# A change to a kernel

A Trainium2 kernel in raw Bass. Each change is traced through the code before it is run; then its result is given, and at the end why.

## The inputs

From the reference program:

~~~python
D_MODEL = 1024
BATCH = 1
SEQ = 1024
DEPTH = 1
GRID_W = 64
NORM_EPS = 1e-6
NEG_INF = -1e30
HY_D = D_MODEL // 4
HY_EMB = 33
HY_BANDS = (HY_EMB - 1) // 2
HY_FFN = 64
HY_MIN_DECAY = math.log(1e-2) / 1.5
HY_MAX_DECAY = math.log(1e-2) / 0.3
RW_N = 64
RW_D = D_MODEL // 2
RW_H = RW_D // RW_N
RW_W_LORA = 64
RW_A_LORA = 64
RW_G_LORA = 128
RW_GN_EPS = 64e-5
NA_HD = 64
NA_D = D_MODEL // 4
NA_H = NA_D // NA_HD
NA_KR = 8
NA_KC = 16
MIX_D = HY_D + RW_D + NA_D
IN_SIZES = (3 * HY_D, 3 * RW_D, RW_G_LORA, 2 * RW_W_LORA, 2 * RW_A_LORA, 3 * NA_D)
IN_D = sum(IN_SIZES)
MOE_GROUPS = 4
MOE_PER_GROUP = 8
MOE_EXPERTS = MOE_GROUPS * MOE_PER_GROUP
MOE_TOPK = 2
MOE_FF = 512
MOE_BLOCK = 256
kernel_name = 'hybrid_hyena_rwkv7_natten_hmoe_encoder'
~~~

The reference program's inputs, by name, type and shape:

~~~text
x: float32 [1, 1024, 1024]
norm1_g: float32 [1, 1024]
w_in: float32 [1, 1024, 3456]
hy_conv_w: float32 [1, 3, 768]
hy_conv_b: float32 [1, 768]
hy_w1: float32 [1, 33, 64]
hy_b1: float32 [1, 64]
hy_w2: float32 [1, 64, 64]
hy_b2: float32 [1, 64]
hy_w3: float32 [1, 64, 64]
hy_b3: float32 [1, 64]
hy_wout: float32 [1, 64, 512]
hy_freq: float32 [1, 64]
hy_skip: float32 [1, 256]
rw_mu: float32 [1, 3, 2, 512]
rw_w0: float32 [1, 2, 512]
rw_w2: float32 [1, 2, 64, 512]
rw_a0: float32 [1, 2, 512]
rw_a2: float32 [1, 2, 64, 512]
rw_kk: float32 [1, 512]
rw_ka: float32 [1, 512]
rw_rk: float32 [1, 8, 64]
rw_g2: float32 [1, 128, 512]
rw_ln_w: float32 [1, 512]
rw_ln_b: float32 [1, 512]
na_rpb: float32 [1, 4, 15, 31]
w_out: float32 [1, 1024, 1024]
norm2_g: float32 [1, 1024]
moe_wg: float32 [1, 1024, 4]
moe_bg: float32 [1, 4]
moe_we: float32 [1, 1024, 32]
moe_be: float32 [1, 32]
moe_w1: float32 [1, 32, 1024, 512]
moe_w3: float32 [1, 32, 1024, 512]
moe_w2: float32 [1, 32, 512, 1024]
norm_f_g: float32 [1024]
~~~

## The kernel

This version passes the check below. Parts that the changes do not touch are left out, as marked.

~~~python
# ... lines 1 to 3 stand in the diff
from concourse import mybir
from contextlib import ExitStack, contextmanager
class Memory:
    pass
F32 = mybir.dt.float32
F32R = mybir.dt.float32r
I32 = mybir.dt.int32
U32 = mybir.dt.uint32
ALU = mybir.AluOpType
# ... lines 13 to 15 left out
P = 128
D = 1024
L = 1024
KD = D // P
NT = L // P
HALF = 512
# ... lines 22 to 31 left out
def bcast(ap, n, at=1):
    shape = list(ap.shape)
    shape.insert(at, n)
    return ap.unsqueeze(at).to_broadcast(shape)
def split_matmul(e, out, lhs, rhs, first, last):
    for n, (a, b) in enumerate(((0, 0), (0, 1), (1, 0))):
        m = e.matmul(out, lhs[a], rhs[b], start=first and n == 0, stop=last and n == 2)
# ... lines 39 to 43 left out
CH = 64
# ... lines 45 to 48 left out
HF = HALF
# ... lines 50 to 56 left out
def front(nc, A, S, sem):
    ctx = ExitStack()
    with ctx:
        sb = lambda n, s, t=F32: ctx.enter_context(nc.sbuf_tensor(n, s, t))
        ps = lambda n, s: ctx.enter_context(nc.psum_tensor(n, s, F32))
# ... lines 62 to 68 left out
        bank = [ps(f"a_b{j}", [P, HALF]) for j in range(8)]
# ... lines 70 to 73 left out
        both = lambda i: max(full(i, 0), full(i, 1))
# ... lines 75 to 129 left out
        with nc.Block() as block:
            @block.sync
            def _(e):
                e.dma_start(S.ident[:, :], A["ident"]).then_inc(g_in, 16)
# ... lines 134 to 178 left out
                for to, of in ((pos, "hy_pos"), (w1, "hy_w1"), (w2, "hy_w2"), (w3, "hy_w3"), (fb, "hy_fb"), (wout, "hy_wout")):
                    e.dma_start(to, A[of]).then_inc(fil_in, 16)
# ... lines 181 to 210 left out
            def _(e):
                def turn_x(t):
# ... lines 213 to 215 left out
                    for k in range(KD):
                        m = e.transpose(tp[t % 2][k // 4][:, k % 4, :], xt[t][:, k * P:(k + 1) * P], S.ident[:, :])
# ... lines 218 to 277 left out
                def spread(u):
                    e.wait_ge(kinv_ready, u + 1)
                    for t in range(4):
                        for h in range(2):
                            m = e.matmul(kinv[h * 64:h * 64 + 64, t * P:(t + 1) * P],
                                         small[:, t, h:h + 1].to_broadcast([P, 64]), S.ident[:, :], start=True, stop=True)
# ... lines 284 to 332 left out
            def _(e):
# ... lines 334 to 345 left out
                def high(i):
                    e.wait_ge(w_in[i % 4], 16 * (i // 4 + 1))
                    if i >= 2:
                        e.wait_ge(p_full, both(i - 2))
                    e.activation(wh[i % 2][:, :, :], raw(i), ACT.Copy).then_inc(w_high, 1)
                def keep(i):
# ... lines 352 to 363 left out
                    else:
# ... lines 365 to 367 left out
                        e.activation(S.proj[:, t, 0:HALF], pp[i % 2][0][:, :], ACT.Copy).then_inc(kept_a, 1)
# ... lines 369 to 420 left out
                def gate_copy(u):
                    e.wait_ge(gate_full, u + 1)
                    e.drain()
                    e.activation(x2[1], gated[:, :], ACT.Copy).then_inc(gate_done, 1)
                def gate_out(u):
# ... lines 426 to 428 left out
                    e.activation(S.proj[:, T_R + p, at:at + HF], gated[:, :], ACT.Copy, scale=pcol(p, C_LNW)).then_inc(gate_free, 1)
# ... lines 430 to 501 left out
            def _(e):
# ... lines 503 to 548 left out
                def filter_taps(t):
# ... lines 550 to 553 left out
                    e.tensor_tensor(fl[b][:, :, :], pf[b][:, :].rearrange("p (d c) -> p d c", d=2),
                                    bcast(window[:, t, :], 2), ALU.mult).then_inc(windowed, 1)
# ... lines 556 to 576 left out
                def shifts(u):
                    p, at = span(u)
                    e.drain()
                    for o, t, c, ready in ((rr, T_R, MU_R, mid_r), (kk, T_K, MU_K, mid_k), (vv[u % 2], T_V, MU_V, mid_v)):
                        u_t = S.proj[:, t + p, :]
                        first, last = (1 if at == 0 else 0), (HF - 1 if at else HF)
# ... lines 583 to 588 left out
                        e.scalar_tensor_tensor(out=o[:, 0:last], in0=u_t[:, at + 1:at + 1 + last], scalar=pcol(p, c + 1),
                                               in1=o[:, 0:last], op0=ALU.mult, op1=ALU.add).then_inc(shifted, 1)
# ... lines 591 to 637 left out
                def products(u):
                    p, at = span(u)
                    e.wait_ge(kinv_full, u + 1)
                    e.scalar_tensor_tensor(out=kn, in0=kk, scalar=pcol(p, C_KK), in1=kinv[:, :], op0=ALU.mult, op1=ALU.mult
                                           ).then_inc(kk_free, 1)
                    e.drain()
                    for d in range(2):
                        e.tensor_tensor(a2[d], a2[d], kn, ALU.mult)
                        e.scalar_tensor_tensor(out=ea2[d], in0=kn, scalar=-1.0, in1=ea2[d], op0=ALU.mult, op1=ALU.mult
                                               ).then_inc(ra_done, 1)
                        e.drain()
                        e.tensor_tensor(a2[d], a2[d], en2[d], ALU.mult).then_inc(b_done, 1)
                        e.drain()
                        e.tensor_tensor(en2[d], en2[d], kd2[d], ALU.mult).then_inc(k_done, 1)
                    e.sem_inc(unit_done, 1)
# ... lines 653 to 720 left out
def mixers(nc, A, S, sem):
    ctx = ExitStack()
    with ctx:
        sb = lambda n, s, t=F32: ctx.enter_context(nc.sbuf_tensor(n, s, t))
        ps = lambda n, s: ctx.enter_context(nc.psum_tensor(n, s, F32))
# ... lines 726 to 733 left out
        x0, zc = S.late[:, 0:2, :], S.late[:, 2:4, :]
# ... lines 735 to 770 left out
        with nc.Block() as block:
            @block.sync
            def _(e):
# ... lines 774 to 791 left out
                e.dma_start(S.level[:, :, :], A["rw_level"]).then_inc(tables_in, 16)
# ... lines 793 to 834 left out
            def _(e):
# ... lines 836 to 855 left out
                def back(n):
# ... lines 857 to 870 left out
                def piece(n):
                    if n < 8 * FH:
                        spectrum(n)
                    else:
                        back(n - 8 * FH)
                def turn_values(s):
                    if s >= 2:
                        e.wait_ge(v_kept, s - 1)
                    for p in range(NPAIR):
                        m = e.transpose(t_ps[s % 2][:, p, :], S.proj[:, T_NV + p, s * HD:s * HD + P], S.ident[:, :])
# ... lines 881 to 897 left out
                for r in range(ROWS):
                    for p in range(NPAIR):
                        e.wait_ge(exps[p], r + 1)
                        for c in range(4):
                            m = e.transpose(t_ps[p][:, c, :], sc[p][:, c * P:(c + 1) * P], S.ident[:, :])
# ... lines 903 to 914 left out
                    for p in range(NPAIR):
                        e.wait_ge(o_kept[p], r + 1)
                        e.transpose(f_ps[p], od[p][:, :], S.ident[:, :]).then_inc(f_full[p], 1)
# ... lines 918 to 921 left out
            def _(e):
# ... lines 923 to 952 left out
                def transform(done, before):
# ... lines 954 to 960 left out
                    for co in range(2 * HY_C):
                        if before < 8 * FH + BACK.index((co, FH - 1)) + 1 <= done:
                            outputs_of(co)
                        if co == 1 and before < 8 * FH + 2 * FH <= done:
                            e.drain()
                            e.tensor_tensor(S.mix[:, 0, :], zc[:, 0, :], x0[:, 0, :], ALU.mult)
# ... lines 967 to 1014 left out
                e.tensor_tensor(S.mix[:, 1, :], zc[:, 1, :], x0[:, 1, :], ALU.mult)
            @block.scalar
            def _(e):
                def odd_sums(done, before):
                    for i in range(FH):
                        if before < 8 * i + 4 <= done:
# ... lines 1021 to 1023 left out
                            e.activation(odd[:, 0, :, :], pk[1], ACT.Copy).then_inc(k_odd, 1)
                        if before < 8 * i + 8 <= done:
                            e.wait_ge(z_full, i + 1)
                            e.activation(odd[:, 1, :, :], pzf[1], ACT.Copy).then_inc(z_odd, 1)
                e.wait_ge(par_in, 16)
                for c in range(HY_C):
                    m = e.activation(zc[:, c, :], zc[:, c, :], ACT.Copy, scale=skip[:, c:c + 1])
                m.then_inc(skipped, 1)
                odd_sums(PRE, 0)
                for r in range(ROWS):
# ... lines 1034 to 1037 left out
                    for p in range(NPAIR):
                        e.wait_ge(p_turned[p], r + 1)
                        e.activation(pt[p][:, :, :], t_ps[p][:, :, :], ACT.Copy).then_inc(p_kept[p], 1)
                    odd_sums(done_by(r - 1), done_by(r - 2))
LEVELS = 6
# ... lines 1043 to 1045 left out
GP = 2
STEPS = TILES // GP
SLOTS = 9
S_AKV, S_A, S_K, S_V, S_B, S_BR, S_BA, S_KR, S_KA = range(SLOTS)
HU = 4
# ... lines 1051 to 1098 left out
def load_operands(e, S, n, paced=False):
# ... lines 1100 to 1106 left out
def rwkv_scan(nc, A, S, sem):
    ctx = ExitStack()
    with ctx:
        sb = lambda n, s, t=F32: ctx.enter_context(nc.sbuf_tensor(n, s, t))
        ps = lambda n, s: ctx.enter_context(nc.psum_tensor(n, s, F32))
        room = lambda t, n: S.proj[:, t:t + n, :].rearrange("p t c -> p (t c)")
        n_rec = GP * 2 * 2 * SLOTS * CH
        op, op_in = [operands(S, j) for j in range(2)], S.op_in
        rec = [room(T_G, 9)[:, j * n_rec:(j + 1) * n_rec].rearrange("p (g h d c) -> p g h d c", g=GP, h=2, d=2)
               for j in range(2)]
        y = room(T_K, 8).rearrange("p (d n c) -> p d n c", d=2, n=TILES)
        mask, level = S.mask, S.level
        eye, eyes = sb("s_eye", [P, CH]), sb("s_eyes", [P, HU, CH])
# ... lines 1120 to 1127 stand in the diff
        mq = sb("s_mq", [P, 2, GP * 2, 2 * CH])
        st = [sb(f"s_st{j}", [P, GP, 2, CH]) for j in range(2)]
        mid = sb("s_mid", [P, GP, 2, CH])
        stat = sb("s_stat", [P, 2, 2, 8])
        lv = [ps(f"s_lv{k}", [P, 2, HALF]) for k in range(GP)]
        wb = [ps(f"s_w{k}", [P, 2, HALF]) for k in range(2)]
        w = [wb[k][:, j, :] for k in range(2) for j in range(2)]
# ... lines 1135 to 1141 stand in the diff
        trb = [t.rearrange("p (s c) -> p s c", s=4) for t in w[2:4]]
        akvb = wb[1][:, :, 0:HU * CH].rearrange("p d (u c) -> p d u c", u=HU)
        yb = [t[:, 0:GP * 2 * CH].rearrange("p (g d c) -> p g d c", g=GP, d=2) for t in w[2:4]]
        nb = [t[:, GP * 2 * CH:HALF].rearrange("p (g d c) -> p g d c", g=GP, d=2) for t in w[2:4]]
        hs = [slice(0, CH), slice(CH, P)]
        slot = lambda j, g, h, d, s: rec[j][:, g, h, d, s * CH:(s + 1) * CH]
        units = [(h, d) for h in range(2) for d in range(2)]
        quarters = ((0, 0), (1, 1), (0, 1), (1, 0))
        eye_ready, eyes_ready = sem("s_eye_ready"), sem("s_eyes_ready")
        op_free = sem("s_op_free")
        g_full, g_kept, turned, tm_kept = sem("s_g_full"), sem("s_g_kept"), sem("s_turned"), sem("s_tm_kept")
        h1_ready, al_ready, t1_kept = sem("s_h1_ready"), sem("s_al_ready"), sem("s_t1_kept")
        x_full, x_kept, th_full, th_kept = sem("s_x_full"), sem("s_x_kept"), sem("s_th_full"), sem("s_th_kept")
# ... lines 1155 to 1161 stand in the diff
        unit_rows = lambda u: (4 + u if u < 4 else NT + u) + 1
        def steps(first, body, last):
            first(0)
            for n in range(STEPS):
                body(n, n - 1 if n else None, n + 1 if n + 1 < STEPS else None)
            last(STEPS - 1)
        with nc.Block() as block:
            @block.sync
            def _(e):
# ... lines 1171 to 1174 left out
                for k in range(KD):
                    if k % 4 == 0:
                        e.wait_ge(summed_c, STEPS - 1 + k // 4)
                    e.dma_start(S.proj[:, WO_T + k, :], A["w_out"][:, k, :]).then_inc(S.wo_in[k // 2], 16)
            @block.tensor
            def _(e):
                mm = e.matmul
                def inverse_applied(m):
                    j = m % 2
                    e.wait_ge(hf_kept, m * 2 + 2)
                    e.wait_ge(akv_kept, m + 1)
                    for g in range(GP):
                        for u, (h, d) in enumerate(units):
                            for c in range(2):
                                r = hs[c ^ d]
                                i = mm(pub[d][hs[c], 2 * g + h, :], hf[r, g, u, :], rec[j][r, g, h, d, 0:2 * CH], start=True, stop=True)
                            if g == GP - 1 and h == 1:
                                i.then_inc(pu_full, 1)
                def outputs_by_v(m):
                    j = m % 2
                    e.wait_ge(akv_kept, min(m + 2, STEPS))
                    for g in range(GP):
                        for h, d in units:
                            for c in hs:
                                mm(yb[h][c, g, d, :], slot(j, g, h, d, S_KR)[c, :], slot(j, g, h, d, S_V)[c, :],
                                   start=(g == 0 and d == 0), stop=False, skip_group_check=True)
                def chunk_maps(m):
                    j = m % 2
                    e.wait_ge(pu_kept, m * 2 + 2)
                    for g in range(GP):
                        for d in range(2):
                            for c, h in quarters:
                                i = mm(mqb[c][hs[h], 2 * g + d, :], pu[hs[c], d, 2 * g + h, CH:2 * CH],
                                       rec[j][hs[c], g, h, d, S_B * CH:(S_BR + 1) * CH], start=True, stop=True)
                    i.then_inc(mq_full, 1)
                def chunk_sums(m):
                    j = m % 2
                    e.wait_ge(by_u, m + 1)
                    for g in range(GP):
                        for d in range(2):
                            for c, h in quarters:
                                r = hs[c]
                                mm(nb[c][hs[h], g, d, :], slot(j, g, h, d, S_B)[r, :], pu[r, d, 2 * g + h, 0:CH],
                                   start=False, stop=False, skip_group_check=True)
                            for c, h in quarters:
                                r = hs[c]
                                i = mm(nb[c][hs[h], g, d, :], slot(j, g, h, d, S_K)[r, :], slot(j, g, h, d, S_V)[r, :],
                                       start=False, stop=False, skip_group_check=True)
                    i.then_inc(summed_c, 1)
                def outputs_by_u(m):
                    j = m % 2
                    for g in range(GP):
                        for h, d in units:
                            for c in hs:
                                i = mm(yb[h][c, g, d, :], slot(j, g, h, d, S_BR)[c, :], pu[c, d, 2 * g + h, 0:CH],
                                       start=False, stop=False, skip_group_check=True)
                    i.then_inc(by_u, 1)
                def states(m, c):
                    if c == 0:
                        e.wait_ge(mq_kept, m + 1)
                        e.wait_ge(summed_c, m + 1)
                    e.wait_ge(c_kept, m * 2 + (c + 1))
                    for g in range(GP):
                        for d in range(2):
                            k = c if d == 0 else 1 - c
                            for h in hs:
                                i = mm(nb[k][h, g, d, :], mq[h, k, 2 * g + d, 0:CH], (st[m % 2], mid)[c][h, g, d, :],
                                       start=False, stop=True, skip_group_check=True)
                    i.then_inc(c_full, 1)
                def outputs_by_state(m):
                    e.wait_ge(c_kept, m * 2 + 3)
                    for g in range(GP):
                        for d in range(2):
                            for h, c in quarters:
                                s0 = (st[m % 2], mid)[c if d == 0 else 1 - c]
                                i = mm(yb[h][hs[c], g, d, :], mq[hs[h], c, 2 * g + d, CH:2 * CH], s0[hs[h], g, d, :],
                                       start=False, stop=True, skip_group_check=True)
                    i.then_inc(y_full, 1)
                def products(f, g, back):
                    j = f % 2
                    if g == 0:
                        e.wait_ge(op_in[j], (f // 2 + 1) * 64)
                        if back is not None:
                            e.wait_ge(mq_kept, back + 1)
                    else:
                        e.wait_ge(g_kept, f * 2 + 1)
                    for k, s in ((0, OP_B), (1, OP_K)):
                        for h, c in quarters:
                            mm(gb[h][hs[c], 0, k, :], op[j][hs[h], g, 0, s, hs[c]],
                               op[j][hs[h], g, 0, OP_R:OP_A + 1, hs[c]], start=True, stop=True)
                    ra = op[j][:, g, 1, OP_R:OP_A + 1, :].rearrange("p s (c t) -> p (s c) t", c=2)
                    for h, c in quarters:
                        mm(gb[h][hs[c], 1, 1, :], op[j][hs[h], g, 1, OP_K, hs[c]],
                           ra[hs[h], 0:4:3, :] if c == 0 else ra[hs[h], 1:3, :], start=True, stop=True)
                    for h, c in quarters:
                        mm(gb[h][hs[c], 1, 0, 0:CH], op[j][hs[h], g, 1, OP_B, hs[c]], ra[hs[h], c, :], start=True, stop=True)
                    for h, c in quarters:
                        i = mm(gb[h][hs[1 - c], 1, 0, CH:2 * CH], op[j][hs[h], g, 1, OP_B, hs[c]], ra[hs[h], 3 - c, :],
                               start=True, stop=True)
                    i.then_inc(g_full, 1)
                def turn(f, g, back):
                    j = f % 2
                    if g == 1:
                        e.wait_ge(tm_kept, f * 4 + 2)
                    elif back is not None:
                        e.wait_ge(y_kept, back + 1)
                    for d in range(2):
                        for s in range(OP_A, N_OP):
                            i = e.transpose(trb[d][:, s - OP_A, :], op[j][:, g, d, s, :], S.ident[:, :])
                    i.then_inc(turned, 1)
                def a_k_v(f):
                    j = f % 2
                    e.wait_ge(tm_kept, f * 4 + 4)
                    e.wait_ge(g_kept, f * 2 + 2)
                    for g in range(GP):
                        for h, d in units:
                            for c in range(2):
# ... lines 1292 to 1358 stand in the diff
                    chunk_maps(m)
                    outputs_by_u(m)
                    chunk_sums(m)
                    states(m, 0)
                    states(m, 1)
                    outputs_by_state(m)
                steps(first, step, last)
            @block.vector
            def _(e):
                def maps(m):
                    e.wait_ge(mq_full, m + 1)
                    for c in range(2):
                        i = e.tensor_tensor(mq[:, c, :, :], mqb[c][:, :, :],
                                            ir[m % 2][:, c, :, :, :].rearrange("p e q c -> p e (q c)"), ALU.add)
                    i.then_inc(mq_kept, 1)
                def states(m, c):
                    e.wait_ge(c_full, m * 2 + (c + 1))
                    p, i = m // NT * GP, m % NT
                    for d in range(2):
                        k = c if d == 0 else 1 - c
                        s = e.tensor_tensor((mid, st[1 - m % 2])[c][:, :, d, :], nb[k][:, :, d, :],
                                            carry[:, p:p + GP, d, 2 * i + c].unsqueeze(2).to_broadcast([P, GP, CH]),
                                            ALU.mult)
                    s.then_inc(c_kept, 1)
                def products(f, g):
                    e.wait_ge(g_full, f * 2 + (g + 1))
                    for h in range(2):
                        i = e.tensor_tensor(rec[f % 2][:, g, h, :, S_BR * CH:SLOTS * CH].rearrange("p d (k c) -> p d k c", k=2),
                                            gb[h][:, :, :, :], bcast(mask[:, :, :], 2, 2), ALU.mult)
                    i.then_inc(g_kept, 1)
# ... lines 1389 to 1392 left out
                def blocks(f):
                    e.wait_ge(h1_ready, f * 2 + 2)
                    e.transpose(t1[:, :, :].rearrange("p u c -> p (u c)"), h1[:, :, :].rearrange("p u c -> p (u c)")
                                ).then_inc(t1_kept, 1)
                def step(n, back, front):
                    for l in range(1, LEVELS):
                        for g in range(GP):
# ... lines 1400 to 1417 stand in the diff
                        if l == 4 and unit_of(n) is not None:
                            unit_variance(e, y, stat, unit_of(n), (u_squared, unit_of(n) + 1), u_eps)
# ... lines 1420 to 1428 stand in the diff
                    products(f, 0)
                    products(f, 1)
                    turned_kept(f, 0)
                    turned_kept(f, 1)
                    blocks(f)
                def last(m):
                    unit_mean(e, y, stat, NORM_UNITS - 2, (u_summed, NORM_UNITS - 1))
                    unit_centre(e, y, stat, NORM_UNITS - 2, u_centred)
                    maps(m)
                    states(m, 0)
                    states(m, 1)
# ... lines 1440 to 1450 left out
                steps(first, step, last)
            @block.scalar
            def _(e):
                def inverse_applied(m):
                    for d in range(2):
                        e.wait_ge(pu_full, m * 2 + (d + 1))
                        e.activation(pu[:, d, :, :], pub[d][:, :, :], ACT.Copy).then_inc(pu_kept, 1)
                def outputs(m):
# ... lines 1459 to 1461 left out
                    for h in range(2):
                        o = e.activation(yt[:, p * GP:(p + 1) * GP, TILE_ORDER.index(i), :, hs[h]], yb[h][:, :, :, :], ACT.Copy)
                    o.then_inc(y_kept, 1)
                def turned_kept(f, g):
                    e.wait_ge(turned, f * 2 + (g + 1))
                    e.activation(rec[f % 2][:, g, :, 0, S_A * CH:S_BR * CH].rearrange("p h (s c) -> p h s c", c=CH),
                                 trb[0].rearrange("p s (h c) -> p h s c", h=2), ACT.Copy).then_inc(tm_kept, 1)
                def receptances(f):
                    j = f % 2
                    e.activation(ir[j][:, :, :, 1, :].rearrange("p c e t -> p e c t"),
                                 op[j][:, :, :, OP_R, :].rearrange("p g d (c t) -> p (g d) c t", c=2), ACT.Copy
                                 ).then_inc(op_free, 1)
                def a_k_v(f):
                    e.wait_ge(akv_full, f + 1)
                    e.activation(rec[f % 2][:, :, :, :, 0:CH].rearrange("p g h d c -> p d (g h) c"), akvb, ACT.Copy
                                 ).then_inc(akv_kept, 1)
                def first(f):
# ... lines 1479 to 1493 stand in the diff
                            outputs(back)
# ... lines 1495 to 1510 stand in the diff
                    outputs(m)
                    unit_root(e, stat, NORM_UNITS - 2, (u_eps, NORM_UNITS - 1), u_root)
                for h in range(2):
                    i = e.activation(eye[hs[h], :], S.ident[hs[h], hs[h]], ACT.Copy)
                i.then_inc(eye_ready, 1)
                e.drain()
                for j in range(2):
                    for c in range(2):
                        e.activation(ir[j][:, c, :, 0, :], bcast(eye[:, :], GP * 2), ACT.Copy)
                e.activation(eyes[:, :, :], bcast(eye[:, :], HU), ACT.Copy).then_inc(eyes_ready, 1)
                steps(first, step, last)
            @block.gpsimd
            def _(e):
                e.wait_ge(eye_ready, 1)
                def levels(f, before):
                    for g in range(GP):
                        ab = rec[f % 2][:, g, :, :, S_BA * CH:S_KR * CH].rearrange("p h d c -> p (h d) c")
                        hh = h1[:, g * HU:(g + 1) * HU, :]
                        e.wait_ge(g_kept, f * 2 + (g + 1))
                        if before is not None and g == 0:
                            e.wait_ge(th_full, before * 10 + 2)
# ... lines 1532 to 1539 stand in the diff
                def unit(u):
                    e.wait_ge(y_kept, unit_rows(u))
                    sum_directions(e, y, u, u_summed)
                def step(n, back, front):
                    if unit_of(n) is not None:
                        unit(unit_of(n))
                    if front is not None:
                        levels(front, n)
                steps(lambda f: levels(f, None), step, lambda m: unit(NORM_UNITS - 2))
def clear_beyond(e, S, zero, done):
    e.dma_start(S.ys[EXPERTS:BLOCKS, :, :].rearrange("b p d -> p b d"), bcast(zero, OVER)).then_inc(done, 16)
# ... lines 1551 to 1559 left out
def output_and_router(nc, A, S, sem, w_in):
    ctx = ExitStack()
    with ctx:
        sb = lambda n, s, t=F32: ctx.enter_context(nc.sbuf_tensor(n, s, t))
        ps = lambda n, s: ctx.enter_context(nc.psum_tensor(n, s, F32))
# ... lines 1565 to 1574 left out
        at = lambda n, s, t: nc.alloc_sbuf_tensor_at(n, s, F32R, offset=S.proj_at + t * L * 4)
# ... lines 1576 to 1606 left out
        with nc.Block() as block:
# ... lines 1608 to 1644 left out
            def _(e):
# ... lines 1646 to 1670 left out
                def turn_y(t, bank):
                    if t >= 2 * (NORM_UNITS // 2 - 1):
                        e.wait_ge(u_normed, 1)
                    for p in range(PAIRS):
                        i = e.transpose(bank[:, p, :], y[:, 0, p * NT + t, :], S.ident[:, :])
# ... lines 1676 to 1679 left out
                for t in range(NT):
# ... lines 1681 to 1689 left out
                    for k in range(KD):
                        i = e.transpose(tp[k // 4][:, k % 4, :], h2[:, k * P:(k + 1) * P], S.ident[:, :])
# ... lines 1692 to 1712 left out
            def _(e):
# ... lines 1714 to 1724 left out
                def choose(t):
# ... lines 1726 to 1745 left out
                    e.tensor_tensor(chosen[:, t, :].rearrange("p (g e) -> p g e", g=G), bcast(osum[:, :], G), of_group, ALU.mult
                                    ).then_inc(m_ready, 1)
                    for k in range(2):
                        e.tensor_tensor(S.picked[:, t, k, :].rearrange("p (g e) -> p g e", g=G), bcast(oe[:, k, :], G),
# ... lines 1750 to 1758 left out
                def place(t):
                    e.wait_ge(ranked, t + 1)
                    e.tensor_tensor(prod[:, :, :], S.picked[:, t, :, :], bcast(pr[:, t, :], 2), ALU.mult)
# ... lines 1762 to 1809 left out
                for t in range(NT):
                    last = t == NT - 1
# ... lines 1812 to 1815 left out
                    if last:
# ... lines 1817 to 1836 left out
            def _(e):
                def high(t):
                    e.wait_ge(gated, t + 1)
                    e.activation(mh[t % 2], token_tile(t), ACT.Copy).then_inc(m_high, 1)
                high(0)
                for k in range(KD):
                    e.wait_ge(S.wo_in[k // 2], 32)
                    e.activation(wh[:, k, :], wo[:, k, :], ACT.Copy).then_inc(w_high, 1)
# ... lines 1845 to 1847 left out
                for t in range(NT):
# ... lines 1849 to 1860 left out
                    e.activation(h2t[:, 4:8, :], tp[1][:, :, :], ACT.Copy).then_inc(kept, 1)
# ... lines 1862 to 1873 left out
    of = A[("moe_w1", "moe_w3", "moe_w2")[n]]
    e.dma_start(room[n][j], of[ds(which, 1), :, :, :].rearrange("o p k c -> (o p) k c")).then_inc(done, 16)
def experts(nc, A, S, sem, w_in):
    ctx = ExitStack()
    with ctx:
        sb = lambda n, s, t=F32: ctx.enter_context(nc.sbuf_tensor(n, s, t))
        ps = lambda n, s: ctx.enter_context(nc.psum_tensor(n, s, F32))
        w1, w3, w2 = room = expert_room(S)
        xg, idx = expert_rows_room(S), S.idx
        act, at = S.proj[:, 26, 0:FF], S.proj[:, 26, FF:2 * FF].rearrange("p (k c) -> p k c", c=P)
# ... lines 1884 to 1891 left out
        py = [ps(f"e_py{j}", [P, HALF]) for j in range(2)]
# ... lines 1893 to 1924 left out
        with nc.Block() as block:
# ... lines 1926 to 1955 left out
            def _(e):
                def turn(j, half_n):
                    e.wait_ge(x_in[j], half_n * 16 + 16)
                    for k in range(KD):
                        m = e.transpose(tp[k // 4][:, k % 4, :], xg[j][:, k:D:KD], S.ident[:, :])
                    m.then_inc(turned, 1)
# ... lines 1962 to 2004 left out
            def _(e):
                def split(j, s):
                    e.activation(rh[s % RING][:, :], piece(j, s), ACT.Copy).then_inc(high, 1)
# ... lines 2008 to 2013 left out
                def expert(j, n, half_n, next_half):
# ... lines 2015 to 2036 left out
                    e.activation(at, pa[:, :, :], ACT.Copy).then_inc(a_kept, 1)
# ... lines 2038 to 2042 left out
                    e.activation(yo[j][:, 0:HALF], py[0][:, :], ACT.Copy).then_inc(y_kept, 1)
# ... lines 2044 to 2061 left out
            def _(e):
# ... lines 2063 to 2072 left out
                tt, sc, d = e.tensor_tensor, e.tensor_scalar, e.drain
                picked = S.picked[:, :, :, :].rearrange("p t k q -> p (t k) q")
                rank = S.rank[:, :, :].rearrange("p t k -> p (t k)")
                def gate_logits():
                    tt(ge[:, :, :], S.logits[:, :, 0:GROUPS], S.gmax[:, :].unsqueeze(2).to_broadcast([P, NT, GROUPS]),
                       ALU.subtract).then_inc(gready, 1)
                    tt(esub[:, :], S.top[:, 1, :], S.top[:, 0, :], ALU.subtract).then_inc(eready, 1)
# ... lines 2080 to 2266 left out
def combine(nc, A, S, sem, out):
    ctx = ExitStack()
    with ctx:
        sb = lambda n, s, t=F32: ctx.enter_context(nc.sbuf_tensor(n, s, t))
        ps = lambda n, s: ctx.enter_context(nc.psum_tensor(n, s, F32))
# ... lines 2272 to 2350 left out
    def sem(name, kept=False):
        s = (whole if kept else ctx).enter_context(nc.semaphore(name))
        if not kept:
            used.append(s)
        return s
    yield sem
    S.cleared.close()
    S.cleared, S.past = ctx, used
# ... lines 2359 to 2361 left out
def program(nc, A, out):
    ctx = ExitStack()
    with ctx:
        sb = lambda n, s, t=F32: ctx.enter_context(nc.sbuf_tensor(n, s, t))
        S = Memory()
        S.cleared, S.past = ExitStack(), []
        S.proj = sb("proj", [P, CT, L])
        S.proj_at = nc.sbuf_base - CT * L * 4
        S.ident, S.ones = sb("ident", [P, P]), sb("ones", [P, 1])
        S.rpar = sb("rpar", [P, PAIRS, N_PAR])
        S.carry = sb("carry", [P, PAIRS, 2, NCH])
        S.norm = sb("hy_norm", [P, HY_C])
        S.x2 = S.proj[:, 0:NT, :]
        dram = lambda n, s, t=F32: nc.dram_tensor(n, s, t, kind="Internal").ap()
        S.ops = dram("scan_operands", (PAIRS, 2, NT, P, N_OP, P))
        S.filter = dram("hyena_filter", (P, 2, NT, HY_D))
        S.h2d = dram("h2_rows", (L, D))
        S.ys = dram("expert_rows", (BLOCKS, BLK, D))
        views = lambda t: S.proj[:, t:t + 2, :].rearrange("p t (n c) -> p (t n) c", c=HY_D)
        S.ztok, S.fsum, S.fdif = (views(T_HY + 2 * j) for j in range(3))
        S.cu0 = S.proj[:, T_V + 2:T_V + 4, :].rearrange("p t c -> p (t c)").rearrange(
            "p (o s n f) -> p o s n f", o=2, s=2, n=HT)
        held = ExitStack()
        S.late = held.enter_context(nc.sbuf_tensor("late", [P, 4, L], F32, side="right"))
        with semaphores(nc, ctx, S) as sem:
            front(nc, A, S, sem)
        S.mix = sb("mix", [P, KD, L])
        S.mask = S.proj[:, T_HY, 0:2 * P].rearrange("p (k c) -> p k c", k=2)
        S.level = S.proj[:, T_HY, 2 * P:2 * P + LEVELS * CH].rearrange("p (l c) -> p l c", l=LEVELS)
# ... lines 2391 to 2394 left out
        S.logits, S.gate = sb("logits", [P, NT, NL]), sb("gate", [P, NT, 2])
        S.place = sb("place", [P, NT, 2], U32)
        S.ids = sb("ids", [P, BLOCKS + 1], U32)
        S.picked = sb("picked", [P, NT, 2, EXPERTS])
        S.rank = sb("rank", [P, NT, 2])
        S.total = sb("total", [P, EXPERTS])
        S.gmax, S.top = sb("gmax", [P, NT]), sb("top", [P, 2, NT])
        S.token, S.iota = sb("token", [P, NT]), sb("iota", [P, P])
        S.idx = [sb(f"idx{j}", [P, 1], U32) for j in range(2)]
        S.over = sb("over", [P, OVER + 1], I32)
# ... lines 2405 to 2415 left out
def hyena_consts(I):
    L=1024; D=256
# ... lines 2418 to 2423 left out
    turn=np.arange(L).reshape(512,2).T.reshape(-1)
# ... lines 2425 to 2455 left out
def rw_consts(I):
    o={}
    L=1024
# ... lines 2459 to 2470 left out
    lv=np.stack([(s//(2*b)==t//(2*b))&(s//b!=t//b) for b in (1,2,4,8,16,32)])
# ... lines 2472 to 2491 left out
    I = {name: np.asarray(a) for name, a in inputs.items()}
# ... lines 2493 to 2504 left out
~~~

## The check

Each version is built for the chip and then run in the instruction-level simulator with its race detector on. The run must end, and the outputs must be finite and agree with the reference within bounds. A version can fail by a data race, a semaphore race, a deadlock, NaN or inf, wrong values, a read of memory that it has not written, or a refusal by the build. The simulator fills memory that was never written with NaN and refuses most reads of bytes that still belong to an earlier tile. The race detector takes semaphore waits and drains, with what follows from them, as order. Queue order serves between TensorE's matmuls and transposes, except in the row-tile case below; on another engine it does not order a compute instruction's write after an earlier compute instruction's read, whatever the distance. It also counts as data races, when nothing orders them, two engines on one PSUM bank and 32-partition quadrant, reads included; two matmuls from different row tiles of one tiling mode into one bank and quadrant; and two Pool instructions in which different Q7 cores both read or both write the same 16 partitions, the cores being counted from each operand's start partition. A wait on an engine's compute instruction covers its earlier compute instructions. Most reads of SBUF or PSUM bytes last written under another tensor's name are refused, padding included.

## Change 1, to the kernel above

~~~diff
--- before.py
+++ after.py
@@ -1,3 +1,4 @@
+import itertools
 import math
 import numpy as np
 import concourse.bass as bass
@@ -1120,8 +1121,7 @@
         carry = sb("s_carry", [P, PAIRS, 2, NCH])
         al = sb("s_al", [P, LEVELS - 1, 2 * HU, CH])
         h1, t1 = sb("s_h1", [P, 2 * HU, CH]), sb("s_t1", [P, 2 * HU, CH])
-        tt, xx = sb("s_tt", [P, GP, HU, CH]), sb("s_xx", [P, GP, 2, 2, CH])
-        hu = sb("s_hu", [P, GP, 2, 2 * CH])
+        th, xx = sb("s_th", [P, GP, 2, 2, 2, CH]), sb("s_xx", [P, GP, 2, 2, CH])
         hf = sb("s_hf", [P, GP, HU, CH])
         pu = sb("s_pu", [P, 2, HU, 2 * CH])
         ir = [sb(f"s_ir{j}", [P, 2, GP * 2, 2, CH]) for j in range(2)]
@@ -1135,7 +1135,8 @@
         bank = [t.rearrange("p (q c) -> p q c", q=4) for t in (*(lv[k][:, j, :] for k in range(GP) for j in range(2)), *w)]
         xs = [t[:, :, 0:2 * CH].rearrange("p b (q c) -> p b q c", q=2) for t in lv]
         ts = [t[:, :, 2 * CH:4 * CH].rearrange("p b (q c) -> p b q c", q=2) for t in lv]
-        hus = [t[:, 0, 4 * CH:8 * CH].rearrange("p (q c) -> p q c", q=2) for t in lv]
+        us = [t[:, :, 4 * CH:6 * CH].rearrange("p b (q c) -> p b q c", q=2) for t in lv]
+        both = [t[:, :, 2 * CH:6 * CH] for t in lv]
         pub = [t.rearrange("p (u c) -> p u c", u=HU) for t in w[0:2]]
         mqb = [t.rearrange("p (e c) -> p e c", e=GP * 2) for t in w[0:2]]
         gb = [t.rearrange("p (d k c) -> p d k c", d=2, k=2) for t in w[0:2]]
@@ -1155,7 +1156,7 @@
         hf_kept, akv_full, akv_kept = sem("s_hf_kept"), sem("s_akv_full"), sem("s_akv_kept")
         pu_full, pu_kept, mq_full, mq_kept = sem("s_pu_full"), sem("s_pu_kept"), sem("s_mq_full"), sem("s_mq_kept")
         c_full, c_kept, y_full, y_kept = sem("s_c_full"), sem("s_c_kept"), sem("s_y_full"), sem("s_y_kept")
-        by_u, summed_c, hu_kept = sem("s_by_u"), sem("s_summed_c"), sem("s_hu_kept")
+        by_u, summed_c = sem("s_by_u"), sem("s_summed_c")
         u_summed, u_centred, u_squared, u_eps, u_root, u_normed = (
             sem(f"s_u_{n}") for n in ("summed", "centred", "squared", "eps", "root", "normed"))
         unit_of = lambda n: n - 6 if 6 <= n < 10 else n - 10 if 14 <= n < STEPS else None
@@ -1292,67 +1293,96 @@
                                 i = mm(akvb[hs[c ^ d], d, 2 * g + h, :], slot(j, g, h, d, S_KA)[hs[c], :],
                                        slot(j, g, h, d, S_V)[hs[c], :], start=True, stop=True)
                     i.then_inc(akv_full, 1)
+                cells = lambda order: [tuple(dict(zip(order, bits))[k] for k in "qpc")
+                                       for bits in itertools.product(range(2), repeat=3)]
+                def level_one(n):
+                    e.wait_ge(t1_kept, n + 1)
+                    e.wait_ge(al_ready, n * LEVELS + 2)
+                    for g in range(GP):
+                        for q, p, c in cells("qpc"):
+                            u = g * HU + 2 * q + p
+                            i = mm(xs[g][hs[c], p, q, :], al[hs[c], 0, u, :], t1[hs[c], u, :], start=True, stop=True)
+                        i.then_inc(x_full, 1)
+                def level_one_applied(n):
+                    for g in range(GP):
+                        e.wait_ge(x_kept, n * 10 + (g + 1))
+                        if n:
+                            e.wait_ge(hf_kept, (n - 1) * 2 + (g + 1))
+                        for q, p, c in cells("qpc"):
+                            mm(ts[g][hs[c], p, q, :], h1[hs[c], g * HU + 2 * q + p, :], xx[hs[c], g, p, q, :], start=True, stop=True)
+                    for g in range(GP):
+                        for q, p, c in cells("qpc"):
+                            i = mm(us[g][hs[p], c, q, :], xx[hs[c], g, p, q, :], h1[hs[c], g * HU + 2 * q + p, :], start=True, stop=True)
+                        i.then_inc(th_full, 1)
+                def half_and_other(l, q, p):
+                    return (p, q) if l % 2 == 0 else (q, p)
+                def level(n, l):
+                    e.wait_ge(al_ready, n * LEVELS + (l + 1))
+                    for g in range(GP):
+                        e.wait_ge(th_kept, n * 8 + (2 * (l - 2) + g + 1))
+                        for q, p, c in cells("qpc" if l % 2 == 0 else "pqc"):
+                            r, o = half_and_other(l, q, p)
+                            b, k = half_and_other(max(l - 1, 2), q, p)
+                            i = mm(xs[g][hs[r], c, o, :], al[hs[c], l - 1, g * HU + 2 * q + p, :], th[hs[c], g, b, 0, k, :],
+                                   start=True, stop=True)
+                        i.then_inc(x_full, 1)
+                def level_applied(n, l):
+                    for g in range(GP):
+                        e.wait_ge(x_kept, n * 10 + (2 * (l - 1) + g + 1))
+                        def factors(q, p, c):
+                            r, o = half_and_other(l, q, p)
+                            return r, o, th[hs[r], g, c if l == 2 else o, 1, o if l == 2 else c, :], xx[hs[r], g, c, o, :]
+                        for q, p, c in cells("qpc" if l % 2 == 0 else "pqc"):
+                            r, o, h, x = factors(q, p, c)
+                            lhs, rhs = (x, h) if l == LEVELS - 1 else (h, x)
+                            i = mm(ts[g][hs[c], r, o, :], lhs, rhs, start=True, stop=True)
+                        if l < LEVELS - 1:
+                            for q, p, c in cells("cqp"):
+                                r, o, h, x = factors(q, p, c)
+                                i = mm(us[g][hs[o], r, c, :], x, h, start=True, stop=True)
+                        i.then_inc(th_full, 1)
                 def step(n, back, front):
-                    nothing = lambda: None
-                    fill = [nothing] * 10
-                    if back is not None:
-                        fill[0] = lambda: (inverse_applied(back), outputs_by_v(back))
-                        fill[1] = lambda: (chunk_maps(back), outputs_by_u(back))
-                        fill[2] = lambda: chunk_sums(back)
-                        fill[3] = lambda: states(back, 0)
-                        fill[5] = lambda: states(back, 1)
-                        fill[6] = lambda: outputs_by_state(back)
-                    if front is not None:
-                        fill[4] = lambda: products(front, 0, back)
-                        q6 = fill[6]
-                        fill[6] = lambda: (products(front, 1, back), q6())
-                        fill[7] = lambda: turn(front, 0, back)
-                        fill[8] = lambda: turn(front, 1, back)
-                        fill[9] = lambda: a_k_v(front)
-                    pairs = [(q, p) for q in range(2) for p in range(2)]
-                    e.wait_ge(t1_kept, n + 1)
-                    for l in range(1, LEVELS):
-                        first, last = l == 1, l == LEVELS - 1
-                        e.wait_ge(al_ready, n * (LEVELS - 1) + l)
-                        for g in range(GP):
-                            if not first:
-                                e.wait_ge(th_kept, n * 8 + (2 * (l - 2) + g + 1))
-                            elif n:
-                                e.wait_ge(hf_kept, (n - 1) * 2 + (g + 1))
-                            for q, p in pairs:
-                                u = 2 * q + p
-                                for c in range(2):
-                                    to = xs[g][hs[c], p, q, :] if first else xs[g][hs[p], c, q, :]
-                                    i = mm(to, al[hs[c], l - 1, g * HU + u, :],
-                                           t1[hs[c], g * HU + u, :] if first else tt[hs[c], g, u, :], start=True, stop=True)
-                            if first:
-                                i.then_inc(x_full, 1)
-                        if not first:
-                            for g in range(GP):
-                                for q in range(2):
-                                    i = e.transpose(hus[g][:, q, :], tt[:, g, 2 * q:2 * q + 2, :].rearrange("p u c -> p (u c)"),
-                                                    S.ident[:, :])
-                                i.then_inc(x_full, 1)
-                        fill[2 * l - 2]()
-                        for g in range(GP):
-                            e.wait_ge(x_kept, n * 10 + (2 * (l - 1) + g + 1))
-                            if not first:
-                                e.wait_ge(hu_kept, n * 8 + (2 * (l - 2) + g + 1))
-                            for q, p in pairs:
-                                u = 2 * q + p
-                                for c in range(2):
-                                    h0 = h1[hs[c], g * HU + u, :] if first else hu[hs[p], g, q, c * CH:(c + 1) * CH]
-                                    x0 = xx[hs[c], g, p, q, :] if first else xx[hs[p], g, c, q, :]
-                                    lhs, rhs = (x0, h0) if last else (h0, x0)
-                                    i = mm(ts[g][hs[c], p, q, :], lhs, rhs, start=True, stop=True)
-                            i.then_inc(th_full, 1)
-                        fill[2 * l - 1]()
+                    def inside(l):
+                        if l == 1:
+                            if back is not None:
+                                inverse_applied(back)
+                            a_k_v(n)
+                        if l == 2 and back is not None:
+                            outputs_by_v(back)
+                            outputs_by_u(back)
+                        if l == 3:
+                            if back is not None:
+                                states(back, 1)
+                            if front is not None:
+                                products(front, 0, back)
+                        if l == 4 and front is not None:
+                            products(front, 1, back)
+                        if l == 5 and front is not None:
+                            turn(front, 1, back)
+                    def between(l):
+                        if l == 1 and back is not None:
+                            chunk_maps(back)
+                        if l == 2 and back is not None:
+                            chunk_sums(back)
+                            states(back, 0)
+                        if l == 3 and back is not None:
+                            outputs_by_state(back)
+                        if l == 4 and front is not None:
+                            turn(front, 0, back)
+                    level_one(n)
+                    inside(1)
+                    level_one_applied(n)
+                    between(1)
+                    for l in range(2, LEVELS):
+                        level(n, l)
+                        inside(l)
+                        level_applied(n, l)
+                        between(l)
                 def first(f):
                     products(f, 0, None)
                     products(f, 1, None)
                     turn(f, 0, None)
                     turn(f, 1, None)
-                    a_k_v(f)
                 def last(m):
                     inverse_applied(m)
                     outputs_by_v(m)
@@ -1400,18 +1430,18 @@
                             e.wait_ge(x_full, n * 10 + (2 * (l - 1) + g + 1))
                             e.tensor_tensor(xx[:, g, :, :, :].rearrange("p b q c -> p b (q c)"), lv[g][:, :, 0:2 * CH],
                                             eyes[:, :, :].rearrange("p (b q) c -> p b (q c)", b=2), ALU.add).then_inc(x_kept, 1)
-                        if l == 1 and back is not None:
-                            maps(back)
                         if l == 1 and unit_of(n) is not None:
                             unit_mean(e, y, stat, unit_of(n), (u_summed, unit_of(n) + 1))
                         if l == 2 and back is not None:
-                            states(back, 0)
+                            maps(back)
                         if l == 2 and unit_of(n) is not None:
                             unit_centre(e, y, stat, unit_of(n), u_centred)
+                        if l == 2 and back is not None:
+                            states(back, 0)
+                        if l == 3 and back is not None:
+                            states(back, 1)
                         if l == 3 and front is not None:
                             products(front, 0)
-                        if l == 3 and back is not None:
-                            states(back, 1)
                         if l == 4 and front is not None:
                             products(front, 1)
                             turned_kept(front, 0)
@@ -1420,9 +1450,6 @@
                     if front is not None:
                         blocks(front)
                         turned_kept(front, 1)
-                    for g in range(GP):
-                        e.wait_ge(th_full, n * 10 + (8 + g + 1))
-                        e.tensor_copy(hf[:, g, :, :].rearrange("p (q b) c -> p b q c", b=2), ts[g][:, :, :, :]).then_inc(hf_kept, 1)
                     if unit_of(n) is not None:
                         unit_scale(e, y, stat, unit_of(n), (u_root, unit_of(n) + 1), u_normed)
                 def first(f):
@@ -1479,15 +1506,11 @@
                     turned_kept(f, 0)
                     turned_kept(f, 1)
                     receptances(f)
-                    a_k_v(f)
                 def step(n, back, front):
                     if back is not None:
                         inverse_applied(back)
+                    a_k_v(n)
                     for l in range(1, LEVELS):
-                        if l > 1:
-                            for g in range(GP):
-                                e.wait_ge(x_kept, n * 10 + (2 * (l - 1) + g + 1))
-                                e.activation(hu[:, g, :, :], hus[g], ACT.Copy).then_inc(hu_kept, 1)
                         if l == 3 and unit_of(n) is not None:
                             unit_square(e, y, unit_of(n), (u_centred, unit_of(n) + 1), u_squared)
                         if l == 4 and back is not None:
@@ -1495,16 +1518,19 @@
                         if l < LEVELS - 1:
                             for g in range(GP):
                                 e.wait_ge(th_full, n * 10 + (2 * (l - 1) + g + 1))
-                                e.activation(tt[:, g, :, :].rearrange("p (q b) c -> p b q c", b=2), ts[g][:, :, :, :], ACT.Copy
+                                e.activation(th[:, g, :, :, :, :].rearrange("p b k q c -> p b (k q c)"), both[g], ACT.Copy
                                              ).then_inc(th_kept, 1)
                         if l == 4 and front is not None:
                             turned_kept(front, 0)
                     if unit_of(n) is not None:
                         unit_root(e, stat, unit_of(n), (u_eps, unit_of(n) + 1), u_root)
+                    for g in range(GP):
+                        e.wait_ge(th_full, n * 10 + (8 + g + 1))
+                        e.activation(hf[:, g, :, :].rearrange("p (b q) c -> p b q c", b=2), ts[g][:, :, :, :], ACT.Copy
+                                     ).then_inc(hf_kept, 1)
                     if front is not None:
                         turned_kept(front, 1)
                         receptances(front)
-                        a_k_v(front)
                 def last(m):
                     inverse_applied(m)
                     unit_square(e, y, NORM_UNITS - 2, (u_centred, NORM_UNITS - 1), u_squared)
@@ -1532,8 +1558,10 @@
                         e.tensor_tensor(hh, ab, bcast(level[:, 0, :], HU), ALU.mult)
                         e.drain()
                         e.tensor_tensor(hh, hh, bcast(eye[:, :], HU), ALU.add).then_inc(h1_ready, 1)
+                        e.tensor_tensor(al[:, 0, g * HU:(g + 1) * HU, :], ab, bcast(level[:, 1, :], HU), ALU.mult
+                                        ).then_inc(al_ready, 1)
                     ab = rec[f % 2][:, :, :, :, S_BA * CH:S_KR * CH].rearrange("p g h d c -> p (g h d) c")
-                    for l in range(1, LEVELS):
+                    for l in range(2, LEVELS):
                         if before is not None:
                             e.wait_ge(x_full, before * 10 + 2 * l)
                         e.tensor_tensor(al[:, l - 1, :, :], ab, bcast(level[:, l, :], 2 * HU), ALU.mult).then_inc(al_ready, 1)
~~~

### Trace

1. Hunks in the diff's order.
- `import itertools` is added.
- `tt` and `hu` go. `th` `[P, GP, 2, 2, 2, CH]` arrives.
- `hus` goes. `us` (columns 256:384 of both banks of `lv[g]`) and `both` (columns 128:384) arrive.
- `hu_kept` goes.
- TensorE `step` is rewritten into `level_one`, `level_one_applied`, `level`, `level_applied`, `inside` and `between`. `a_k_v` moves from the step before into step n.
- VectorE: `maps` and `states` move, and the `hf` copy goes.
- ScalarE: the `hu` copies go, `a_k_v(n)` moves, `th` is filled from `both`, and the `hf` copy arrives after level 5.
- Pool: `al[:, 0]` is written per g, and the later loop starts at l = 2.

2. Space. `tt` was 2·4·64·4 = 2048 bytes a partition and `hu` 2·2·128·4 = 2048. `th` is 2·8·64·4 = 4096. Nothing grows. `both[g]` is 2 banks of 256 columns, and the `th` side `p b (k q c)` is 2 by 256, so the shapes agree.

3. Counts. `al_ready` gets 2 from the g loop and 4 from l = 2..5, so 6 = LEVELS a step. `level_one` waits `n * LEVELS + 2`, and `level` waits 3..6 above the base. `x_full`, `x_kept` and `th_full` each get 2 in level 1 and 8 in levels 2..5, making 10. `th_kept` gets 8, awaited as 1..8. `hf_kept` gets 2. All agree.

4. Is every byte of `th` written before `level(n, 2)` reads it? In level 1, `ts[g][hs[c], p, q]` and `us[g][hs[p], c, q]` run over all eight cells, so both 128-column views are full. In levels 2..4, `ts[hs[c], r, o]` and `us[hs[o], r, c]` also run over all eight. The copy waits `th_full`, which follows the `us` loop. No unwritten byte is read there.

5. Does the moved `a_k_v(n)` deadlock or overrun? It waits `tm_kept` 4n+4 and `g_kept` 2n+2, both produced in step n-1 or in `first`. ScalarE takes `inverse_applied(back)`, then `a_k_v(n)`, which is TensorE's order. `outputs_by_v(back)` waits `akv_kept` n+1, so the `w[2:4]` banks are read out before they are rewritten. `inverse_applied(back)` writes `w[0:2]` after `t1_kept` n+1. VectorE's `blocks` follows its reads of `gb`, so that is ordered as well.

6. VectorE against the TensorE order. `maps(back)` after the l = 2 sums needs `mq_full` from `between(1)`. `states(back, 0)` needs `between(2)`, whose `level_applied(n, 2)` needs only the l = 2 `x_kept`, already given. `states(back, 1)` comes in `inside(3)`, ahead of VectorE's wait. `turn(front, 0)` needs `y_kept` from ScalarE's `outputs` at l = 4, fed by `between(3)`. No cycle appears.

7. The removed waits. Before, each g of level 1 had `elif n: e.wait_ge(hf_kept, (n - 1) * 2 + (g + 1))` ahead of its first write into `xs[g]`. Now `level_one(n)` waits only `t1_kept` n+1 and `al_ready` 6n+2, then writes `xs[g][hs[c], p, q, :]`. The `hf_kept` wait stands in `level_one_applied`, after those writes. Does anything else order them after the `hf` read?

8. Take the change from step 0 to step 1. In step 0, `level_applied(0, 5)` writes `ts[g]` in columns 128:256 and raises `th_full` to 9 and 10. `between(5)` is empty, so `level_one(1)` follows at once. ScalarE waits `th_full` 9 and 10 and reads `ts[g][:, :, :, :]` into `hf`, both banks of `lv[g]`, all partitions. `level_one(1)` writes columns 0:128 of the same banks and quadrants.

9. Candidate orders for that pair. `t1_kept` 2 comes from VectorE's `blocks(1)`, which follows the l = 5 `xx` sums and waits `h1_ready`; VectorE no longer touches `hf`. `al_ready` 8 comes from Pool, after `g_kept` and `th_full` 2. The last TensorE wait on ScalarE's or VectorE's work before the write is `x_kept` 10, raised before the `ts` matmuls. None of these follows the ScalarE copy, so the pair is unordered. Disjoint columns do not help. The Trainium skill's page "PSUM — Partial Sum Buffer" says a TensorE write and a ScalarE read in one bank and quadrant collide even at disjoint columns.

10. Row tiles within level 1. `ts[g][hs[c], p, q]` contracts over `hs[c]`: bank p, half c, row tile c. `us[g][hs[p], c, q]` also contracts over `hs[c]`: bank c, half p, row tile c. Bank 1, half 0 therefore receives `ts` from row tile 0 (p = 1, c = 0) and `us` from row tile 1 (c = 1, p = 0). Only queue order stands between them: after the g = 1 `x_kept` and `hf_kept` waits, which depend on earlier work, `ts[1]` and `us[0]` follow directly. Both are 64-row, 64-column matmuls, one tiling mode. The skill's PSUM page states that different row tiles may not access one bank at the same time and that software must synchronise them. In this kernel `chunk_sums` waits `by_u` at such a change of row tile. This is a second unordered pair, present already at n = 0.

11. Levels 2..5 for the same question. `xs` is bank c from row tile c; `ts` and `us` are bank r from row tile r. Row tile equals bank throughout, and `th_kept` stands between level 1 and level 2. These close.

12. Weighing. Counts, space, shapes and progress hold. Two unordered PSUM pairs remain. The `ts`/`us` row-tile pair of level 1 comes first in time, at n = 0. The `level_one` write against ScalarE's `hf` read follows at n = 1. The second rests on a wait moved below the write it guarded, and no other chain replaces it. Both are of the same class, and the race detector judges by order rather than by timing luck. The forecast is a data race on PSUM banks.

Verdict before the run: it fails with a data race (chance of passing: 5 in 100).

### Result

The version failed with a data race.

~~~text
PsumBankConflict: PSUM bank conflict (core 0): PE WRITE(s_lv0) and the earlier PE WRITE(s_lv0) both use PSUM bank 1, partitions 0-31, and nothing orders them: the earlier instruction is PE instruction #2143 and engine PE is only synchronized with PE instructions through #2120. PSUM collision: two Tensor Engine matmuls from different row tiles (stationary operands at SBUF partitions 0 and 64, tiling mode 64x64) write the same PSUM bank quadrant (partitions 0-63 and 0-63) without ordering. The PE array runs different row tiles of one tiling mode concurrently; on trn2 this is NRT error 1004 (PSUM_COLLISION) at 4 or more fp32 columns per matmul and silently wrong sums at 1-2 columns.
Prior Instruction I-5536 :  PE Matmult out=[dt.float32@s_lv0_set+704:[[1024, 64], [1, 64]]] in=[dt.float32@s_xx_set+192:[[512, 64], [1, 64]], dt.float32@s_h1_set+192:[[512, 64], [1, 64]]] start_tensor_calc=True stop_tensor_calc=True tile_size=(64, 64) tile_position=(0, 0) 
Current Instruction I-5548 :  PE Matmult out=[dt.float32@s_lv0_set+768:[[1024, 64], [1, 64]]] in=[dt.float32@s_h1_set+32768:[[512, 64], [1, 64]], dt.float32@s_xx_set+32768:[[512, 64], [1, 64]]] start_tensor_calc=True stop_tensor_calc=True tile_size=(64, 64) tile_position=(64, 0) 
~~~

## Trying a fix

Step 10 found the reported fault: `s_lv0` columns 192 and 256 of bank 1, row tiles 0 and 64. `us` needs a wait on the last `ts` matmul, as `by_u` serves `chunk_sums`. Steps 7 to 9 found the other: `hf_kept` must again precede the first `xs[g]` write.

~~~diff
--- before.py
+++ after.py
@@ -1157,5 +1157,5 @@
         pu_full, pu_kept, mq_full, mq_kept = sem("s_pu_full"), sem("s_pu_kept"), sem("s_mq_full"), sem("s_mq_kept")
         c_full, c_kept, y_full, y_kept = sem("s_c_full"), sem("s_c_kept"), sem("s_y_full"), sem("s_y_kept")
-        by_u, summed_c = sem("s_by_u"), sem("s_summed_c")
+        by_u, summed_c, ts_full = sem("s_by_u"), sem("s_summed_c"), sem("s_ts_full")
         u_summed, u_centred, u_squared, u_eps, u_root, u_normed = (
             sem(f"s_u_{n}") for n in ("summed", "centred", "squared", "eps", "root", "normed"))
@@ -1300,4 +1300,6 @@
                     e.wait_ge(al_ready, n * LEVELS + 2)
                     for g in range(GP):
+                        if n:
+                            e.wait_ge(hf_kept, (n - 1) * 2 + (g + 1))
                         for q, p, c in cells("qpc"):
                             u = g * HU + 2 * q + p
@@ -1307,8 +1309,8 @@
                     for g in range(GP):
                         e.wait_ge(x_kept, n * 10 + (g + 1))
-                        if n:
-                            e.wait_ge(hf_kept, (n - 1) * 2 + (g + 1))
                         for q, p, c in cells("qpc"):
-                            mm(ts[g][hs[c], p, q, :], h1[hs[c], g * HU + 2 * q + p, :], xx[hs[c], g, p, q, :], start=True, stop=True)
+                            i = mm(ts[g][hs[c], p, q, :], h1[hs[c], g * HU + 2 * q + p, :], xx[hs[c], g, p, q, :], start=True, stop=True)
+                    i.then_inc(ts_full, 1)
+                    e.wait_ge(ts_full, n + 1)
                     for g in range(GP):
                         for q, p, c in cells("qpc"):
~~~

`ts_full` rises once a step, on the last `ts` matmul, and its wait covers every earlier one, so no `us` write meets an open `ts` write. The moved `hf_kept` wait orders `level_one` after ScalarE's read and after level 5's other row tile. ScalarE's copy needs only work of the earlier step, so no cycle arises. One semaphore replaces the removed `hu_kept`. A further fault behind left-out lines is the remaining risk. Chance of passing: 87 in 100.

The patched version passed the check.

The run confirms the two-part patch, though not on a chip; neither part was tested alone. The patch cures the fault: the `ts_full` wait orders the matmuls themselves. It also holds `us[0]` until `ts[1]` ends, more than that bank needs. The moved `hf_kept` wait gives up `level_one` running ahead of the `hf` copy and restores the order that the kernel had before the change. It could instead stand once, for both g, ahead of the loop.

## Why change 1 failed

The deciding rule, in the message and the skill's PSUM page, is that matmuls from different row tiles of one tiling mode may not write one bank and quadrant unsynchronised. Level 1 before the change had no `us`, and its `xs` and `ts` kept row tile c in half c, so inside level 1 no wait between row tiles was needed. On trn2 the pair gives error 1004, here at 64 columns, so the fault is real on a chip.

The trace in hindsight. Step 10 decided it.

Step 9 is false in "The last TensorE wait on ScalarE's or VectorE's work before the write is `x_kept` 10": `level_one(1)` itself waits later, on `t1_kept` 2 from VectorE. That wait does not follow the `hf` copy either, so the unordered pair stands.

Step 12 is false in "Two unordered PSUM pairs remain": there is a third. Level 5's `ts[g][hs[c], r, o]` writes bank r from row tile r, and the next step's `xs[g][hs[c], p, q, :]` writes bank p, half c, from row tile c. Where p and c differ, the row tile changes in one bank and half, and with the `hf_kept` wait moved below only queue order lies between; step 11 looks inside levels 2 to 5 and from level 1 to level 2, not from one step to the next.

The first run stopped before the second fault of steps 7 to 9, and no run shows it alone. In the patched version the `hf_kept` wait stands before the `xs` writes again and closes both that pair and the third. The pass also bears out the trace's counts and progress.

To carry over. When a change adds a group of matmuls to a PSUM bank, or moves a wait that stands between two groups there, tabulate row tile, bank and partition half for both groups. Where the row tile changes in one bank and quadrant under one tiling mode, look for a wait that follows the earlier group's completion, directly or through another engine, or for an explicit drain of TensorE between the groups.
